# A change to a kernel

A Trainium2 kernel in raw Bass. Each change is traced through the code before it is run; then its result is given, and at the end why.

## The inputs

From the reference program:

~~~python
D_MODEL = 1024
BATCH = 1
SEQ = 512
DEPTH = 2
GRID_W = 64
CTX_LEN = 256
D_MIX = D_MODEL
HEAD_DIM = 64
POOL_GROUPS = 4
POOL_WINDOWS = (2, 4, 8, 16)
POOL_DIM = D_MIX // 4
POOL_GROUP_DIM = POOL_DIM // POOL_GROUPS
NA_HEADS = (D_MIX - POOL_DIM) // 2 // HEAD_DIM
NA_DIM = NA_HEADS * HEAD_DIM
NA_KH = 8
NA_KW = 16
RET_HEADS = (D_MIX - POOL_DIM - NA_DIM) // HEAD_DIM
RET_DIM = RET_HEADS * HEAD_DIM
RET_CHUNK = 128
D_FF = 2816
CONV_W = 3
ROPE_BASE = 10000.0
ROT_QUARTER = HEAD_DIM // 4
EPS = 1e-6
NEG_INF = -1e30
IN_SIZES = (POOL_DIM, NA_DIM, NA_DIM, NA_DIM, RET_DIM, RET_DIM, RET_DIM, RET_DIM)
IN_DIM = sum(IN_SIZES)
SPLIT_POINTS = tuple(int(s) for s in np.cumsum(IN_SIZES)[:-1])
DEPTH_2 = 1
MEM_TOKENS = 256
MLA_HEADS = 8
MLA_NOPE = 64
MLA_ROPE = 32
MLA_V = 64
MLA_Q_RANK = 256
MLA_KV_RANK = 128
Q_BLOCK = 128
HY_WIDTH = D_MODEL - MLA_HEADS * MLA_V
HY_ORDER = 2
HY_DIRS = 2
HY_BANDS = 16
HY_EMB = 1 + 2 * HY_BANDS
HY_FFN = 64
HY_TARGET = 1e-2
OFF_Q = 0
def setup_inputs(seed=0):
    out = dict(first_inputs(seed))
    for name, value in second_inputs(seed + 1).items():
        if name != "x":
            out[name + "_2"] = value
    return out
def setup_inputs(seed=0):
    import zlib
    import numpy as np
    out = dict(_drawn_inputs(seed))
    spreads = {}
    factors = {'norm1_g': 3.088,
     'na_rpb': 8.0,
     'ret_gn_g': 7.065,
     'norm2_g': 2.959,
     'conv_b': 2.903,
     'q_norm_g_2': 3.444,
     'hy_freq_2': 5.769,
     'attn_out_g_2': 3.779,
     'hy_out_g_2': 3.539,
     'cross_norm_g_2': 8.0,
     'mem_norm_g_2': 8.0,
     'ffn_norm_g_2': 2.827,
     'b_route_group_2': 23.953,
     'b_route_expert_2': 14.23,
     'final_norm_g_2': 7.795}
    for name, (base, spread) in spreads.items():
        noise = np.random.default_rng([zlib.crc32(name.encode()), seed]).standard_normal(out[name].shape)
        drawn = base * np.exp(spread * noise) if base else spread * noise
        out[name] = __import__('jax').numpy.asarray(drawn.astype(out[name].dtype))
    for name, factor in factors.items():
        out[name] = (out[name] * factor).astype(out[name].dtype)
    return out
~~~

## The kernel

This version passes the check below. Parts that the changes do not touch are left out, as marked.

~~~python
import contextlib
import dataclasses
import math
import numpy as np
import concourse.bass as bass
from concourse import mybir
from concourse.alu_op_type import AluOpType as ALU
F32 = mybir.dt.float32
F32R = mybir.dt.float32r
ACT = mybir.ActivationFunctionType
AX = mybir.AxisListType.X
P = 128
D = 1024
KT = D // P
S = 512
# ... lines 16 to 21 left out
HEAD = 64
# ... lines 23 to 27 left out
STRIP = 2048
RING = 3
MLA_HEADS = 8
MEM_HEADS = 4
EXPERTS = 32
# ... lines 33 to 36 left out
NFFT = 2 * S
# ... lines 38 to 46 left out
MQ, MKV, MKR, HY = 0, 2, 3, 4
# ... lines 48 to 78 left out
PLAN = strip_plan()
STRIPS = len(PLAN)
WIDTH = [len(rows) // P * len(cols) for _, rows, cols in PLAN]
# ... lines 82 to 86 left out
    def __init__(self):
        self.at, self.n = {}, 0
    def add(self, name, count):
        self.at[name] = self.n
# ... lines 91 to 160 left out
        first = q < 80
# ... lines 162 to 168 left out
    weight = np.where(low == 0, 1.0, 2.0) / NFFT
    cos, sin = np.cos(angle(n, low)) * weight, np.sin(angle(n, low)) * weight
# ... lines 171 to 194 left out
    earlier = p < np.arange(P)[None, :]
# ... lines 196 to 224 left out
    both = np.concatenate([x[name][0].reshape(EXPERTS, KT, P, 256) for name in ("w_gate_2", "w_up_2")], axis=3)
# ... lines 226 to 241 left out
class Signal:
    def __init__(self, nc, name):
        self.sem = nc.alloc_semaphore(name)
        self.base = self.n = 0
    def up(self, by=1):
        self.n += by
        return self.sem
    def at(self, k):
        return self.base + k
    def now(self):
        return self.base + self.n
# ... lines 253 to 255 left out
def settle(engine, instruction, signal):
    instruction.then_inc(signal.up(), 1)
    engine.wait_ge(signal.sem, signal.now())
class Unit:
    def __init__(self, need, weight, tiles, partitions, width, rows=None, first=0, onto=False, carry=False):
        self.need, self.weight, self.tiles, self.rows, self.onto, self.carry = need, weight, tiles, rows, onto, carry
        self.partitions, self.width, self.first = partitions, width, first
        self.pieces = [(a, b) for a, b in ((first, min(first + width, 512)), (512, first + width)) if a < b]
class Deferred:
    def __init__(self, b, l, which, need_ctx, squares, rstd, rooms, stream_first=False):
        self.b, self.l, self.which = b, l, which
        self.first = 0 if need_ctx else CTX
# ... lines 268 to 276 left out
    def high(self, act, k):
        room = self.rooms[k][1]
        for a, z, to, s in self.segments:
            act.activation(self.b.rounded(room[:, to:to + z - a]), self.b.h[:, k, a:z], ACT.Identity,
                           scale=self.b.gains[:, self.l, s, self.which, k:k + 1])
        return act.activation(self.b.rounded(room[:, self.width:self.width + 2]), self.shift(k), ACT.Copy)
    def low(self, dve, k):
        b, (low, high) = self.b, self.rooms[k]
# ... lines 285 to 289 left out
    def square(self, act, k):
# ... lines 291 to 293 left out
        dst = self.squares[0] if k == 0 else self.squares[1 + (k - 1) % 3]
        act.activation(dst, self.b.h[:, k, 0:self.width], ACT.Square).then_inc(squared.up(), 1)
# ... lines 296 to 321 left out
    def root(self, act, area):
        summed, rooted = self.b.sig("summed"), self.b.sig("rooted")
        act.wait_ge(summed.sem, summed.at(1))
        act.activation(self.rstd, area[:, 0:self.width], ACT.Sqrt, scale=1.0 / D, bias=EPS).then_inc(rooted.up(), 1)
# ... lines 326 to 343 left out
class FilterFeatures:
    def __init__(self, b):
        self.b = b
        self.h = tiles_in(S, b.big[:, 16384:17408])
        b.features = self.h[1]
        self.steps = b.h[0:64, 0:2, S:T]
        self.done, self.ready, self.sined = b.sig("features_done"), b.sig("reduced"), b.sig("sined")
# ... lines 351 to 358 left out
    def on_vector(self, dve, i):
# ... lines 360 to 362 left out
        if i in (2, 5):
            n = i // 5
            value = self.h[n][0:64, :]
            dve.wait_ge(self.done.sem, self.done.at(n + 1))
            settle(dve, dve.tensor_scalar(value, b.bank(1 + 2 * n)[0:64, :], b.v("hy_f", n)[0:64, :], b.v("hy_f", 2 + n)[0:64, :], ALU.add, ALU.mult), vstep)
            b.sine(dve, value.rearrange("p (a c) -> p a c", a=2), self.steps, vstep).then_inc(self.ready.up(), 1)
    def on_scalar(self, act, i):
# ... lines 370 to 373 left out
            act.activation(decay, decay, ACT.Abs)
        if i in (3, 6):
# ... lines 376 to 381 stand in the diff
        self.b, self.rooms, self.totals, self.passing, self.rstd, self.first_rstd = b, rooms, totals, passing, rstd, first_rstd
        self.areas = [b.bank(6), b.bank(7)]
    def high(self, act, k):
        return act.activation(self.b.rounded(self.rooms[k][1]), self.b.x[:, k, :], ACT.Identity, scale=self.b.both_gains[:, k:k + 1])
    def low(self, dve, k):
        low, high = self.rooms[k]
        return dve.scalar_tensor_tensor(out=self.b.rounded(low), in0=self.b.x[:, k, :], scalar=self.b.both_gains[:, k:k + 1],
                                        in1=self.b.rounded(high).bitcast(F32), op0=ALU.mult, op1=ALU.subtract)
    def prepare(self, dve, k):
        pass
    def on_scalar(self, act):
        b = self.b
        squared, added, varied, rooted = b.sig("squared"), b.sig("squares_added"), b.sig("varied"), b.sig("rooted")
        for n in range(2 * KT):
# ... lines 396 to 398 left out
            dst = self.totals[which] if k == 0 else self.passing[which]
            act.activation(dst, b.x[:, k, :], ACT.Square, scale=b.v("final_g", k) if which else 1.0).then_inc(squared.up(), 1)
# ... lines 401 to 425 left out
        settle(dve, dve.scalar_tensor_tensor(out=self.rstd, in0=self.areas[1], scalar=1.0 / D, in1=self.rstd, op0=ALU.mult, op1=ALU.add), varied)
# ... lines 427 to 432 left out
class OutputNorm:
    offset = 0
    def __init__(self, b, rooms, root):
        self.b, self.rooms, self.root = b, rooms, root
# ... lines 437 to 455 left out
class MemoryNorm:
    offset = 0
    def __init__(self, b, rooms, memory, squares, rstd, token_rstd):
        self.b, self.rooms, self.memory, self.squares, self.rstd, self.token_rstd = b, rooms, memory, squares, rstd, token_rstd
        self.areas = [b.bank(7, 256), b.bank(6)]
        self.token_area = b.bank(7)[:, 256:258]
# ... lines 462 to 464 left out
    def high(self, act, k):
        value, gain = self.of(k)
        return act.activation(self.b.rounded(self.rooms[k][1]), value, ACT.Identity, scale=gain)
    def low(self, dve, k):
        (value, gain), (low, high) = self.of(k), self.rooms[k]
# ... lines 470 to 503 left out
class ModulationProducts:
    def __init__(self, b, first, count, bank, partial, resident=None, turn=1):
        self.b, self.first, self.count, self.partial, self.resident = b, first, count, partial, resident
        assert count <= 16
        self.partial_ps, self.sums_ps = bank[:, 0:256], bank[:, 256:512]
        self.copied, self.summed, self.turn = b.sig("partial_copied"), b.sig("partial_summed"), turn
# ... lines 510 to 516 left out
        at = 2 * n
# ... lines 518 to 527 left out
    def copy(self, act):
        act.wait_ge(self.b.done.sem, self.end)
        act.activation(self.partial, self.partial_ps, ACT.Copy).then_inc(self.copied.up(), 1)
# ... lines 531 to 535 left out
    def finish(self, dve, gained=None):
        b, vstep = self.b, self.b.sig("vector_step")
        dve.wait_ge(self.summed.sem, self.summed.at(self.turn))
        ps = self.sums_ps[:, 0:64].rearrange("p (t n s) -> p n t s", t=2, s=2)
# ... lines 540 to 553 left out
class Builder:
    def __init__(self, nc, t, out):
# ... lines 556 to 558 left out
        def alloc(name, cols, twin=False):
            at = (nc.sbuf_base + 31) // 32 * 32
            area = nc.alloc_sbuf_tensor(name, [P, cols], F32)[:, :]
# ... lines 562 to 566 left out
        self.xn = alloc("xn", KT * (T + 2), twin=True)
        self.big = alloc("big", 17664, twin=True)
        self.ring = alloc("ring", (RING + 2) * STRIP, twin=True)
        self.high = [self.ring[:, (RING + i) * STRIP:(RING + i + 1) * STRIP] for i in range(2)]
# ... lines 571 to 575 left out
        self.work = alloc("work", 10872, twin=True)
        self.ps = nc.alloc_psum_tensor("ps", [P, 4096], F32)[:, :]
        self.ident = self.base[:, 0:P]
# ... lines 579 to 582 left out
        self.earlier = self.base[:, 3 * P + 10:4 * P + 10]
# ... lines 584 to 592 left out
        self.ahead = self.turn = 0
        self.freed_at = []
        self.ramp, self.ramp_landed = self.work[:, 9728:10370], nc.alloc_semaphore("ramp_landed")
        self.hyena_landed = nc.alloc_semaphore("hyena_landed")
        self.landed = [nc.alloc_semaphore(f"strip_landed_{i}") for i in range(RING)]
        self.done = self.sig("product_done")
        self.joined = None
    def sig(self, name):
        if name not in self.signals:
            self.signals[name] = Signal(self.nc, name)
        return self.signals[name]
    @contextlib.contextmanager
    def stage(self):
        if self.joined:
            yield self.joined
        else:
            with self.nc.Block(no_gpsimd_drain=True) as block:
                yield block
        for s in self.signals.values():
            s.close()
# ... lines 613 to 618 left out
    def v(self, name, i=0, n=1):
        a = VEC[name] + i
        return self.vec[:, a:a + n]
    def bank(self, b, width=512, rows=P, first=0):
        return self.ps[first:first + rows, b * 512:b * 512 + width]
    def keep_multiplying(self, pe, area, count):
        for _ in range(count):
            pe.matmul(area, self.ones, self.base[:, 0:area.shape[1]], start=True, stop=True)
    def load_strips(self, sp, most=RING):
        self.load_strips_until(sp, min(len(self.freed_at) + most, STRIPS))
# ... lines 629 to 640 left out
    def rounded(self, area):
        return self.twins[area.tensor.name][:, area.offset:area.offset + area.shape[1]]
    def split_high(self, act, value, high):
        return act.activation(self.rounded(high), value, ACT.Copy)
    def high_of(self, n):
        return self.high[(n + self.turn) % 2][:, 0:WIDTH[n]]
    def split_ahead(self, count, first=None):
        views = []
        first = len(self.freed_at) if first is None else first
# ... lines 650 to 652 left out
        self.ahead = count
        return views
    def high_ahead(self, act, views):
        strip_high = self.sig("strip_high")
        for n, value, high in views:
            self.split_high(act, self.strip(act, n), high).then_inc(strip_high.up(), 1)
    def low_ahead(self, dve, views):
        strip_high = self.sig("strip_high")
        for j, (n, value, high) in enumerate(views):
            dve.wait_ge(strip_high.sem, strip_high.at(j + 1))
            self.split_low(dve, value, high)
# ... lines 664 to 669 left out
    def split_low(self, dve, value, high):
        return dve.tensor_tensor(self.rounded(value), value, self.rounded(high).bitcast(F32), ALU.subtract)
    def strips_freed(self, count):
        self.freed_at += [self.done.now()] * count
# ... lines 674 to 677 left out
            def _(act):
                for dst, src in items:
                    act.dma_start(dst, src).then_inc(landed.up(16), 16)
                act.wait_ge(landed.sem, landed.now())
        done, taken = self.done, self.sig("taken_by_vector")
    def project(self, units, strips, finish, sources, banks_each=1, prefetch=None, deferred=None, add=None, gpsimd=None,
                early=None, following_strip=False, loads=None, following_halves=False, after=None, beside=None, tiles_ahead=0, waiting=(0, 0),
                add_from=0, late=range(0), arrive=None, release=None):
        first = len(self.freed_at)
        done, taken = self.done, self.sig("taken_by_vector")
        tile_high, tile_low = self.sig("tile_high"), self.sig("tile_low")
        strip_high, strip_low = self.sig("strip_high"), self.sig("strip_low")
        slots = 8 // banks_each
        ahead, self.ahead = self.ahead, 0
        last_unit = {s: i for i, u in enumerate(units) for s in u.need}
        ends, evicted = [], []
# ... lines 694 to 697 left out
        def place(i):
            a = (i % slots) * banks_each * 512 + units[i].first
            return self.ps[0:units[i].partitions, a:a + units[i].width]
# ... lines 701 to 766 left out
            def _(sp):
                if loads:
                    loads(sp)
                self.load_strips(sp)
                if prefetch:
                    prefetch(sp)
# ... lines 773 to 823 left out
        self.ahead = int(following_strip)
    def attention(self, heads, nq, width, depth, q, k, v, outs, scale, tmp, modulation=None, prefetch=None, ahead=0, normed_pairs=None, paired=None,
                  next_tiles=(), banks=None, arrive=lambda pe, area, n: None):
        nk = width // P
        scored, tk = self.sig("scored"), self.sig("max_taken")
        exped, normed, turned = self.sig("exponentials"), self.sig("normalised"), self.sig("turned")
        copied, valued, stored = self.sig("turned_copied"), self.sig("valued"), self.sig("stored")
        vstep = self.sig("vector_step")
        n_out = len(outs(0))
        units = heads * nq
# ... lines 834 to 844 left out
        views = self.split_ahead(ahead)
# ... lines 846 to 922 left out
            def _(sp):
                if prefetch:
                    prefetch(sp)
                self.load_strips(sp)
# ... lines 927 to 975 left out
                def copy(u):
                    act.wait_ge(turned.sem, turned.at(u + 1))
                    if u >= 4:
                        act.wait_ge(valued.sem, valued.at((u - 4) // group + 1))
                    act.activation(pt[u % 4], tpsum[u % len(tpsum)].rearrange("p (k q) -> p k q", k=nk), ACT.Copy).then_inc(copied.up(), 1)
# ... lines 981 to 1019 left out
        done, evicted, shifted, vstep = self.done, self.sig("taken_by_vector"), self.sig("tile_shifted"), self.sig("vector_step")
        strip_high, strip_low = self.sig("strip_high"), self.sig("strip_low")
# ... lines 1022 to 1025 left out
        finish, add = self.input_finish(0, deferred)
        low_x, high_x = ([self.rounded(r[part]) for r in rooms] for part in (0, 1))
# ... lines 1028 to 1031 left out
        place = lambda i: self.ps[:, i * 1024:(i + 1) * 1024]
        mean_areas = [(self.bank(5), 0, S), (self.bank(7), S, T)]
        ends = []
# ... lines 1035 to 1162 left out
            def _(pool):
                pool.wait_ge(self.edges_landed, 32)
                pool.wait_ge(summed.sem, summed.at(1))
                for n in range(2):
                    pool.wait_ge(shifted.sem, shifted.at(n + 1))
                    self.windows(pool, n, tiles_in(EDGE + S + EDGE + CTX + EDGE, w[:, 6160:6160 + 3 * 792]), True)
                pool.memset(self.bias_rooms[:, 2:4, :, 256:512], 0.0).then_inc(zeroed.up(), 1)
        self.ahead = 1
# ... lines 1171 to 1205 left out
        finish, add = self.input_finish(l, deferred)
        begun = 0 if l else 4
        units = [Unit([(m - begun) // 2], halves(m), range(KT), P, T + 2 if whole[m] else S + 2, first=0 if whole[m] else CTX) for m in range(begun, NPX)]
# ... lines 1209 to 1218 left out
        strip_low, evicted = self.sig("strip_low"), self.sig("taken_by_vector")
# ... lines 1220 to 1252 left out
        for a, b, _ in runs:
# ... lines 1254 to 1263 left out
        values_turned, values_copied, table_landed = self.sig("values_turned"), self.sig("values_copied"), self.sig("table_landed")
        turning = [self.bank(2 + n, 384) for n in range(4)]
        exchange = self.xn[:, 5888:6016]
# ... lines 1267 to 1269 left out
        first, end = (MOD_FIRST, MOD_CONTEXT) if l == 0 else (MOD_SECOND, MOD_STRIPS)
# ... lines 1271 to 1274 left out
        turned, copied, valued, stored = self.sig("turned"), self.sig("turned_copied"), self.sig("valued"), self.sig("stored")
        vstep, zeroed = self.sig("vector_step"), self.sig("zeroed")
        units, ahead = 12, 4
        bias_in = [self.sig(f"bias_landed_{i}") for i in range(ahead)]
        pbuf = [a.rearrange("p (e k) -> p e k", e=2) for a in tiles_in(1024, w[:, 0:3072], self.high[0][:, 0:1024])]
        cos, sin = self.rope_table[:, 0:S], self.rope_table[:, S:2 * S]
        rotated = self.sig("rotated")
# ... lines 1282 to 1338 left out
                def exchange_rows(i):
                    n = 15 + i
                    pe.wait_ge(values_copied.sem, values_copied.at(n - 3))
                    pe.matmul(self.bank(2 + n % 4), exchange, px[:, RQ + i, 0:S], start=True, stop=True).then_inc(values_turned.up(), 1)
# ... lines 1343 to 1383 left out
            def _(sp):
                sp.wait_ge(projected.sem, projected.at(0))
                sp.wait_ge(zeroed.sem, zeroed.at(0))
                for u in range(2, ahead):
                    self.load_bias(sp, l, u)
                sp.dma_start(self.rope_table, self.t["rope"]).then_inc(table_landed.up(16), 16)
                if l == DEPTH - 1:
                    sp.wait_ge(values_turned.sem, values_turned.at(15))
                    self.load_ramp(sp)
                self.load_strips(sp)
            @block.gpsimd
            def _(pool):
                pool.wait_ge(projected.sem, projected.at(0))
                pool.memset(gt[:, 0:2, :, 256:512], 0.0).then_inc(zeroed.up(), 1)
                for u in range(units):
                    pool.wait_ge(inverted.sem, inverted.at(u + 1))
                    for e in range(2):
                        pool.tensor_scalar(pbuf[u % 4][:, e, :], pbuf[u % 4][:, e, :], stat[:, u % 4, 2, e:e + 1], None, ALU.mult).then_inc(normed.up(), 1)
# ... lines 1402 to 1497 left out
        copied, pool_evicted, stored, stepped = self.sig("turned_copied"), self.sig("pool_evicted"), self.sig("stored"), self.sig("vector_step")
# ... lines 1499 to 1899 left out
            def _(sp):
                self.load_strips(sp)
# ... lines 1902 to 2078 left out
    def bigs(self, col, n, width):
        return self.big[:, col:col + n * width].rearrange("p (n t) -> p n t", n=n)
    def xns(self, n, width, col=0):
        return self.xn[:, col:col + n * width].rearrange("p (n t) -> p n t", n=n)
# ... lines 2083 to 2101 left out
    def hyena_filters(self):
# ... lines 2103 to 2117 left out
        with self.stage() as block:
            @block.sync
            def _(sp):
                self.load_transforms(sp)
# ... lines 2122 to 2191 left out
            def _(act):
                for u, (o, t, d) in enumerate(units):
                    if u >= 2:
                        act.wait_ge(multiplied.sem, multiplied.at(u - 1))
                    act.activation(ex[u % 2], decay[:, column(o, d)], ACT.Exp, scale=minus_time[:, t:t + 1]).then_inc(exped.up(), 1)
# ... lines 2197 to 2208 left out
    def second_projection(self):
        p2, norm = self.bigs(0, 16, S), self.pair_norm
# ... lines 2211 to 2240 left out
    def convolve_centre(self, act, i, out):
        src, weight, bias = self.p2[:, HY + i, :], self.v("hy_cw", 12 + i), self.v("hy_cb", i)
# ... lines 2243 to 2252 left out
    def paired_sources(self):
        xn, w = self.xns(KT, S), self.work
# ... lines 2255 to 2259 left out
    def hyena(self):
        p2, u = self.p2, self.xns(4, 3 * S)
# ... lines 2262 to 2265 left out
        done, vstep, conv, turned = self.sig("product_done"), self.sig("vector_step"), self.sig("convolved"), self.sig("turned")
        copied, centre, skip_in = self.sig("copied"), self.sig("centred"), self.sig("inputs_landed")
# ... lines 2268 to 2272 left out
        turns = (0, 1, 2, 3, 8, 9, 4, 5, 10, 11, 6, 7)
        z_turned = turns.index(11) + 1
        y = self.bigs(2048, 8, S)
        folded = [[self.big[:, 6144 + (2 * d + j) * S:6144 + (2 * d + j + 1) * S] for j in range(2)] for d in range(2)]
        kept = [tiles_in(S, self.high[0])[0:4], tiles_in(S, self.big[:, 8192:10240])]
# ... lines 2278 to 2280 left out
        fold_done, filtered, gated = self.sig("folded"), self.sig("filtered"), self.sig("gated")
        skipped, returned, gained = self.sig("skips_weighed"), self.sig("returned"), self.sig("scaled")
        weighed, combined = self.sig("multiplied"), self.sig("combined")
        self.mix = self.bigs(8192, 8, S)
# ... lines 2285 to 2293 stand in the diff
                sp.dma_start(skip, self.t["skip"]).then_inc(skip_in.up(16), 16)
                sp.wait_ge(skipped.sem, skipped.at(8))
# ... lines 2296 to 2301 stand in the diff
                    m, sp = order[o][n], self.spectra[:, o]
                    dve.wait_ge(done.sem, done.at(8 * o + 2 * n + 2))
# ... lines 2304 to 2309 left out
                def gate(o, j):
# ... lines 2311 to 2316 left out
                    dve.wait_ge(vstep.sem, vstep.now() - 1)
                    dve.tensor_tensor(near, near, other, ALU.add).then_inc(vstep.up(), 1)
                    dve.wait_ge(vstep.sem, vstep.now() - 1)
                    dve.tensor_tensor(far, far, other, ALU.subtract).then_inc(vstep.up(), 1)
                    for t, tile in ((j, near), (j + 2, far)):
                        dve.wait_ge(vstep.sem, vstep.now() - (t == j))
                        dve.tensor_tensor(z[t], tile, u[:, t, o * S:(o + 1) * S], ALU.mult).then_inc(gated.up(), 1)
# ... lines 2324 to 2326 left out
                dve.wait_ge(copied.sem, copied.at(z_turned))
# ... lines 2328 to 2330 left out
                for o in range(2):
                    for n in range(4):
                        weigh(o, n)
                    for n in (2, 3):
# ... lines 2335 to 2337 left out
                        dve.tensor_tensor(y[:, 4 + m, :], y[:, 4 + m, :], tmp[2 * n + 1], ALU.add).then_inc(filtered.up(), 1)
                    if o == 1:
                        for n, tiles in enumerate(latent):
                            dve.wait_ge(rooted.sem, rooted.at(n + 1))
                            for m in tiles:
# ... lines 2343 to 2361 stand in the diff
                    if i >= CONVOLVED_AHEAD:
                        pe.wait_ge(conv.sem, conv.at(i - CONVOLVED_AHEAD + 1))
                    if n >= 4:
                        pe.wait_ge(copied.sem, copied.at(n - 3))
                    src = cv[i % 4] if i >= CONVOLVED_AHEAD else p2[:, HY + i, :]
                    for t in range(4):
                        mm = pe.transpose(self.bank(n % 4)[:, t * P:(t + 1) * P], src[:, t * P:(t + 1) * P], self.ident)
                    mm.then_inc(turned.up(), 1)
                self.keep_multiplying(pe, self.bank(7), 2)
# ... lines 2371 to 2373 left out
                for o in range(2):
# ... lines 2375 to 2382 left out
                    for n, m in enumerate(order[o]):
                        if o == 0 and n == 2:
                            pe.wait_ge(copied.sem, copied.at(12))
# ... lines 2386 to 2394 left out
                    for n, m in enumerate(order[o]):
                        if n < 2:
                            pe.wait_ge(combined.sem, combined.at(2 * o + n + 1))
                        else:
                            pe.wait_ge(filtered.sem, filtered.at(2 * o + n - 1))
# ... lines 2400 to 2406 left out
                        if n == 0:
                            pe.wait_ge(weighed.sem, weighed.at(4 * o + 3))
                            if o == 0:
                                pe.wait_ge(squared.sem, squared.at(3))
                                for i, tiles in enumerate(latent):
                                    for t in tiles:
                                        mm = pe.matmul(self.bank(i), self.ones, latent_squares[t], start=t == tiles[0], stop=t == tiles[-1])
# ... lines 2414 to 2431 stand in the diff
                    self.convolve_centre(act, i, cv[i % 4]).then_inc(centre.up(), 1)
                for n, i in enumerate(turns):
                    act.wait_ge(turned.sem, turned.at(n + 1))
                    act.activation(u[:, :, i * P:(i + 1) * P], self.bank(n % 4).rearrange("p (t c) -> p t c", t=4), ACT.Copy).then_inc(copied.up(), 1)
                for m in latents:
                    act.activation(latent_squares[m], p2[:, m, :], ACT.Square).then_inc(squared.up(), 1)
                act.wait_ge(summed.sem, summed.at(1))
                for n in range(2):
                    act.activation(latent_rstd[n], self.bank(n), ACT.Abs_reciprocal_sqrt, scale=1.0 / (len(latent[n]) * P), bias=EPS).then_inc(rooted.up(), 1)
                act.wait_ge(gated.sem, gated.at(4))
                self.high_ahead(act, views)
                for i, m in enumerate(latents):
# ... lines 2444 to 2461 stand in the diff
                for o in range(2):
# ... lines 2463 to 2470 left out
                        pool.tensor_tensor(y[:, 4 + m, :], y[:, 4 + m, :], tmp[2 * n + 1], ALU.add).then_inc(combined.up(), 1)
# ... lines 2472 to 2572 stand in the diff
            next_tiles=[(10 + 4 * i, 1, mix[:, 4 + i, :], room) for i, room in enumerate(self.hyena_high())],
            normed_pairs=NormedPairs(lambda p: mix[:, p, :], tiles_in(S, self.work[:, 6144:7168]), self.work[:, 7168:7680]))
    def hyena_high(self):
        return tiles_in(S, self.work[:, 8448:10496])
    def load_memory(self, sp):
        self.memory, self.memory_landed = self.bigs(0, KT, 256), self.nc.alloc_semaphore("memory_landed")
        sp.dma_start(self.memory, self.t["memory"]).then_inc(self.memory_landed, 16)
    def mixed_projection(self):
        mix, w = self.mix, self.work
# ... lines 2582 to 2584 left out
        rooms = list(zip([mix[:, k, :] for k in (4, 5, 6, 7, 0, 1, 2, 3)], self.hyena_high() + tiles_in(S, w[:, 0:4 * S])))
# ... lines 2586 to 2592 left out
        def square(act, i):
# ... lines 2594 to 2596 left out
            src, total, passes = (self.memory, self.memory_squares, memory_passing) if i < KT else (self.x, self.stream_squares, passing)
            if m >= 4:
                act.wait_ge(added.sem, added.at(i // KT * 7 + m - 3))
            act.activation(total if m == 0 else passes[(m - 1) % 3], src[:, m, :], ACT.Square).then_inc(squared.up(), 1)
# ... lines 2601 to 2606 left out
        def add_squares(pool):
            for i in range(2 * KT):
                m = i % KT
                total, passes = (self.memory_squares, memory_passing) if i < KT else (self.stream_squares, passing)
# ... lines 2611 to 2616 left out
    def memory_sources(self):
        xn, w = self.xns(KT, S), self.work
# ... lines 2619 to 2621 left out
    def memory_attention(self):
# ... lines 2623 to 2625 left out
        units, dst = [], []
# ... lines 2627 to 2647 left out
        self.attention(
# ... lines 2649 to 2653 left out
            scale=1.0 / 16, tmp=self.work, prefetch=self.sparse.load_beside_attention, ahead=2,
# ... lines 2655 to 2661 left out
        def prefetch(sp):
            for dst, src in ((self.route_weights, self.t["route"]), (self.counting, self.t["counting"]), (self.last_gain, self.t["last_gain"])):
                sp.dma_start(dst, src).then_inc(landed.up(16), 16)
# ... lines 2665 to 2690 left out
    def route(self):
# ... lines 2692 to 2702 left out
        e_in, one_1, one_2, rest, weight = take(4, 8), take(4, 8), take(4, 8), take(4, 8), take(4, 8)
        self.comb, chosen_1, chosen_2, chosen, ranked_at = take(4, 32), take(4, 32), take(4, 32), take(4, 32), take(4, 32)
        comb = self.comb
        top, total, v1, v2, p1, p2, m, rstd = (take(4) for _ in range(8))
# ... lines 2707 to 2874 left out
            def _(sp):
                sp.wait_ge(projected.sem, projected.at(0))
                self.sparse.load_beside_routing(sp)
                for t in (0, 2):
                    sp.wait_ge(token_copied.sem, token_copied.at(t + 1))
                    store_tokens(sp, t)
# ... lines 2881 to 2887 left out
            def _(sp):
                with sp.If(flag(sp) == 0):
                    sparse.sync(sp)
                    finish.sync(sp)
                with sp.Else():
                    dense.sync(sp)
                    finish.sync(sp)
            @block.tensor
            def _(pe):
                with pe.If(flag(pe) == 0):
                    sparse.tensor(pe)
                    finish.tensor(pe)
                with pe.Else():
                    dense.tensor(pe)
                    finish.tensor(pe)
            @block.scalar
            def _(act):
                with act.If(flag(act) == 0):
                    sparse.scalar(act)
                    finish.scalar(act)
                with act.Else():
                    dense.scalar(act)
                    finish.scalar(act)
            @block.vector
            def _(dve):
                with dve.If(flag(dve) == 0):
                    sparse.vector(dve)
                    finish.vector(dve)
                with dve.Else():
                    dense.vector(dve)
                    finish.vector(dve)
            @block.gpsimd
            def _(pool):
                with pool.If(flag(pool) == 0):
                    sparse.gpsimd(pool)
                    finish.gpsimd(pool)
                with pool.Else():
                    dense.gpsimd(pool)
                    finish.gpsimd(pool)
# ... lines 2927 to 2950 left out
    def __init__(self, b):
        self.b = b
        self.rows = b.big[:, 8192:16384].rearrange("p (e t c) -> p e t c", e=2, t=4)
        self.y = b.xn[:, 0:4 * D].rearrange("p (t c) -> p t c", t=4)
        self.squares = [b.big[:, i * D:(i + 1) * D] for i in range(2)]
        self.total, self.root = b.small[:, 0:4], b.small[:, 4:8]
        self.paired, self.spread, self.summed, self.squared = b.sig("rows_added"), b.sig("valued"), b.sig("summed"), b.sig("squared")
        self.rooted, self.inverted, self.normalised, self.out_stored = b.sig("rooted"), b.sig("vector_step"), b.sig("normalised"), b.sig("outputs_stored")
# ... lines 2959 to 3133 left out
class SparseExperts:
    pairs = EXPERTS // 2
    def __init__(self, b):
# ... lines 3137 to 3153 left out
        self.stored = [nc.alloc_semaphore(f"rows_stored_{i}") for i in range(2)]
# ... lines 3155 to 3310 left out
~~~

## The check

Each version is built for the chip and then run in the instruction-level simulator with its race detector on. The run must end, and the outputs must be finite and agree with the reference within bounds. A version can fail by a data race, a semaphore race, a deadlock, NaN or inf, wrong values, a read of memory that it has not written, or a refusal by the build. The simulator fills memory that was never written with NaN and refuses most reads of bytes that still belong to an earlier tile.

## Change 1, to the kernel above

~~~diff
--- before.py
+++ after.py
@@ -376,6 +376,80 @@
             n = i // 6
             act.wait_ge(self.ready.sem, self.ready.at(n + 1))
             act.activation(self.h[n][0:64, :], self.h[n][0:64, :], ACT.Sin).then_inc(self.sined.up(), 1)
+class LatentInputs:
+    def __init__(self, b, copied_before, turned, all_turned, gated):
+        self.b, self.first = b, len(b.freed_at)
+        b.latent_inputs = self
+        self.copied_before, self.turned, self.all_turned, self.gated = copied_before, turned, all_turned, gated
+        self.done, self.copied, self.exchanged = b.done, b.sig("copied"), b.sig("rows_exchanged")
+        self.sines_taken, self.cosines_taken, self.rotated = b.sig("sines_taken"), b.sig("cosines_taken"), b.sig("rotated")
+        self.units = [(kind, h) for h in range(MLA_HEADS) for kind in "qk"] + [("v", t) for t in range(4)]
+        self.ends = []
+        table = b.latent_table
+        self.cos, self.sin, self.exchange = table[:, 0:S], table[:, S:2 * S], table[:, 2 * S:2 * S + P]
+        self.sines = [b.work[0:96, 3 * S + i * S:3 * S + (i + 1) * S] for i in range(2)]
+        self.high_w = [b.rounded(b.high_of(self.first + s)) for s in range(2)]
+        self.low_w = [b.rounded(b.ring[:, (self.first + s) % RING * STRIP:(self.first + s) % RING * STRIP + WIDTH[self.first + s]]) for s in range(2)]
+        self.high_x = [b.rounded(a) for a in b.latent_high]
+        self.low_x = [b.rounded(b.p2[:, m, :]) for m in (MQ, MQ + 1, MKV)]
+    def q(self, h):
+        return self.b.big[:, 12288 + h * S:12288 + (h + 1) * S]
+    def k(self, h):
+        room = (0, 3, 6, 9, 1, 4, 7, 10)[h]
+        return self.b.xn[:, room * S:(room + 1) * S]
+    def v(self, t):
+        return self.b.xn[:, (3 * t + 2) * S:(3 * t + 3) * S]
+    def place(self, n):
+        kind, h = self.units[n]
+        return self.b.bank(4 + n % 3)[0:{"q": 96, "k": 64, "v": P}[kind], :]
+    def turned_tile(self, turn):
+        return self.q(turn - 1)[0:96, :] if turn else self.b.p2[0:96, MKR, :]
+    def product(self, pe, n):
+        kind, h = self.units[n]
+        if n >= 3:
+            pe.wait_ge(self.copied.sem, self.copied.at(self.copied_before + n - 2))
+        passes = [(self.high_w, self.low_x), (self.high_w, self.high_x), (self.low_w, self.high_x)]
+        for i, (w, x) in enumerate(passes):
+            if kind == "q":
+                for j in range(2):
+                    weight = w[0].rearrange("p (k c) -> p k c", k=2)[:, j, h * 96:(h + 1) * 96]
+                    mm = pe.matmul(self.place(n), weight, x[j], start=i == 0 and j == 0, stop=i == 2 and j == 1)
+            elif kind == "k":
+                mm = pe.matmul(self.place(n), w[1][:, h * 64:(h + 1) * 64], x[2], start=i == 0, stop=i == 2)
+            else:
+                mm = pe.matmul(self.place(n), x[2][:, h * P:(h + 1) * P], w[1][:, 512:1024], start=i == 0, stop=i == 2)
+        mm.then_inc(self.done.up(), 1)
+        self.ends.append(self.done.now())
+        if (kind, h) in (("q", MLA_HEADS - 1), ("v", 3)):
+            self.b.strips_freed(1)
+    def exchange_rows(self, pe, turn):
+        if turn >= 1:
+            pe.wait_ge(self.copied.sem, self.copied.at(self.copied_before + 2 * turn - 1))
+            pe.wait_ge(self.sines_taken.sem, self.sines_taken.at(turn))
+        pe.matmul(self.b.bank(7)[0:96, :], self.exchange[0:96, 0:96], self.turned_tile(turn), start=True, stop=True).then_inc(self.exchanged.up(), 1)
+    def copy(self, act, n):
+        kind, h = self.units[n]
+        act.wait_ge(self.done.sem, self.ends[n])
+        if kind == "k" and h == 4:
+            act.wait_ge(self.gated.sem, self.gated.at(8))
+        if (kind, h) == ("v", 0):
+            act.wait_ge(self.turned.sem, self.turned.at(self.all_turned))
+        dst = {"q": lambda: self.q(h)[0:96, :], "k": lambda: self.k(h)[0:64, :], "v": lambda: self.v(h)}[kind]()
+        act.activation(dst, self.place(n), ACT.Copy).then_inc(self.copied.up(), 1)
+    def multiply_cosines(self, pool, turn):
+        tile = self.turned_tile(turn)
+        pool.wait_ge(self.exchanged.sem, self.exchanged.at(turn + 1))
+        pool.tensor_tensor(tile, tile, self.cos[0:96, :], ALU.mult).then_inc(self.cosines_taken.up(), 1)
+    def rotate(self, dve, turn):
+        tile, sines = self.turned_tile(turn), self.sines[turn % 2]
+        dve.wait_ge(self.exchanged.sem, self.exchanged.at(turn + 1))
+        settle(dve, dve.tensor_tensor(sines, self.b.bank(7)[0:96, :], self.sin[0:96, :], ALU.mult), self.sines_taken)
+        dve.wait_ge(self.cosines_taken.sem, self.cosines_taken.at(turn + 1))
+        dve.tensor_tensor(tile, tile, sines, ALU.add).then_inc(self.rotated.up(), 1)
+        if turn == 1:
+            dve.wait_ge(self.rotated.sem, self.rotated.at(1))
+        if turn >= 1:
+            dve.tensor_copy(self.k(turn - 1)[64:96, :], self.b.p2[64:96, MKR, :])
 class PairNorm:
     offset = 0
     def __init__(self, b, rooms, totals, passing, rstd, first_rstd):
@@ -2285,9 +2359,12 @@
         gated_at = {0: 1, 2: 2, 1: 3, 3: 4}
         ss, rs = self.small[:, 0:4], self.small[:, 4:8]
         views = self.split_ahead(2)
+        self.ahead = 0
+        strip_high, strip_low = self.sig("strip_high"), self.sig("strip_low")
         next_high, lows_made, table_landed = self.sig("next_high"), self.sig("low_parts_made"), self.sig("table_landed")
         self.latent_high = tiles_in(S, self.work[:, 0:3 * S])
         self.latent_table = self.work[:, 8192:9344]
+        latent_inputs = LatentInputs(self, len(turns), turned, len(turns) + 4, gated)
         with self.stage() as block:
             @block.sync
             def _(sp):
@@ -2296,6 +2373,7 @@
                 sp.wait_ge(gained.sem, gained.at(3))
                 sp.dma_start(self.latent_table, self.t["rope96"]).then_inc(table_landed.up(16), 16)
                 sp.wait_ge(table_landed.sem, table_landed.at(16))
+                self.load_strips(sp)
             @block.vector
             def _(dve):
                 def weigh(o, n):
@@ -2343,19 +2421,26 @@
                                 gain = self.v("q_g", m - MQ) if m != MKV else self.v("kv_g")
                                 dve.scalar_tensor_tensor(out=p2[:, m, :], in0=p2[:, m, :], scalar=gain, in1=latent_rstd[n],
                                                          op0=ALU.mult, op1=ALU.mult).then_inc(gained.up(), 1)
+                        dve.wait_ge(strip_high.sem, strip_high.at(2))
+                        for _, value, high in views:
+                            self.split_low(dve, value, high).then_inc(strip_low.up(), 1)
                     for j in range(2):
                         gate(o, j)
                         if o == 0:
                             dve.wait_ge(gated.sem, gated.at(2 * j + 2))
                             for d, op in ((0, ALU.add), (1, ALU.subtract)):
                                 dve.tensor_tensor(folded[d][j], z[j], z[j + 2], op).then_inc(fold_done.up(), 1)
-                self.low_ahead(dve, views)
+                dve.wait_ge(table_landed.sem, table_landed.at(16))
+                latent_inputs.rotate(dve, 0)
                 dve.wait_ge(rooted.sem, rooted.at(4))
                 dve.tensor_scalar(z[3], z[3], rs[:, 3:4], None, ALU.mult).then_inc(normed.up(), 1)
+                latent_inputs.rotate(dve, 1)
                 for i in (1, 3):
                     dve.wait_ge(turned.sem, turned.at(12 + i + 1))
-                    dve.tensor_scalar(self.mix[:, 4 + i, 0:256], self.bank(4 + i)[:, 0:256], self.v("hyout_g", i), None, ALU.mult)
-                    dve.tensor_scalar(self.mix[:, 4 + i, 256:512], self.bank(4 + i)[:, 256:512][:, ::-1], self.v("hyout_g", i), None, ALU.mult)
+                    dve.tensor_scalar(self.mix[:, 4 + i, 0:256], self.bank(i)[:, 0:256], self.v("hyout_g", i), None, ALU.mult)
+                    dve.tensor_scalar(self.mix[:, 4 + i, 256:512], self.bank(i)[:, 256:512][:, ::-1], self.v("hyout_g", i), None, ALU.mult)
+                for turn in range(2, MLA_HEADS + 1):
+                    latent_inputs.rotate(dve, turn)
             @block.tensor
             def _(pe):
                 for n, i in enumerate(turns):
@@ -2414,18 +2499,33 @@
                                 mm.then_inc(summed.up(), 1)
                             else:
                                 self.keep_multiplying(pe, self.bank(4), 3)
-                self.keep_multiplying(pe, self.bank(4), 11)
+                pe.wait_ge(filtered.sem, filtered.at(4))
+                pe.wait_ge(strip_low.sem, strip_low.at(2))
+                pe.wait_ge(lows_made.sem, lows_made.at(3))
+                pe.wait_ge(gained.sem, gained.at(3))
+                pe.wait_ge(table_landed.sem, table_landed.at(16))
+                latent_inputs.exchange_rows(pe, 0)
+                for n in range(6):
+                    latent_inputs.product(pe, n)
                 pe.wait_ge(normed.sem, normed.at(2))
                 for i in range(4):
                     for t in (0, 2):
-                        pe.transpose(self.bank(4 + i)[:, t * P:(t + 1) * P], z[t][:, i * P:(i + 1) * P], self.ident)
-                self.keep_multiplying(pe, self.bank(0), 3)
+                        pe.transpose(self.bank(i)[:, t * P:(t + 1) * P], z[t][:, i * P:(i + 1) * P], self.ident)
+                latent_inputs.exchange_rows(pe, 1)
+                for n in range(6, 8):
+                    latent_inputs.product(pe, n)
                 pe.wait_ge(normed.sem, normed.at(4))
                 for i in range(4):
                     for t in (1, 3):
-                        mm = pe.transpose(self.bank(4 + i)[:, t * P:(t + 1) * P], z[t][:, i * P:(i + 1) * P], self.ident)
+                        mm = pe.transpose(self.bank(i)[:, t * P:(t + 1) * P], z[t][:, i * P:(i + 1) * P], self.ident)
                     mm.then_inc(turned.up(), 1)
-                self.keep_multiplying(pe, self.bank(0), 4)
+                for n in range(8, 20):
+                    if n % 2 == 0 or n >= 16:
+                        turn = n // 2 - 2 if n < 16 else n - 10
+                        if turn <= MLA_HEADS:
+                            latent_inputs.exchange_rows(pe, turn)
+                    latent_inputs.product(pe, n)
+                self.keep_multiplying(pe, self.bank(0), 3)
             @block.scalar
             def _(act):
                 for i in range(CONVOLVED_AHEAD, 12):
@@ -2444,18 +2544,26 @@
                     act.wait_ge(gained.sem, gained.at(i + 1))
                     self.split_high(act, p2[:, m, :], self.latent_high[i]).then_inc(next_high.up(), 1)
                 for j in range(2):
+                    for n in (2 * j, 2 * j + 1) if j == 0 else (3, 4):
+                        latent_inputs.copy(act, n)
                     for n, t in enumerate((j, j + 2)):
                         act.wait_ge(gated.sem, gated.at(4 + gated_at[t]))
                         act.activation(tmp[t], z[t], ACT.Square, accum_out=ss[:, 2 * j + n:2 * j + n + 1]).then_inc(squared.up(), 1)
                     act.wait_ge(squared.sem, squared.at(5 + 2 * j))
                     act.activation(rs[:, 2 * j:2 * j + 2], ss[:, 2 * j:2 * j + 2], ACT.Abs_reciprocal_sqrt, scale=1.0 / S, bias=EPS).then_inc(rooted.up(), 1)
+                    latent_inputs.copy(act, 2 if j == 0 else 5)
                     act.wait_ge(rooted.sem, rooted.at(3 + j))
                     for n, t in enumerate((0, 2) if j == 0 else (1,)):
                         act.activation(z[t], z[t], ACT.Copy, scale=rs[:, 2 * j + n:2 * j + n + 1]).then_inc(normed.up(), 1)
+                for n in range(6, 8):
+                    latent_inputs.copy(act, n)
                 for i in (0, 2):
                     act.wait_ge(turned.sem, turned.at(12 + i + 1))
-                    act.activation(self.mix[:, 4 + i, 0:256], self.bank(4 + i)[:, 0:256], ACT.Copy, scale=self.v("hyout_g", i))
-                    act.activation(self.mix[:, 4 + i, 256:512], self.bank(4 + i)[:, 256:512][:, ::-1], ACT.Copy, scale=self.v("hyout_g", i))
+                    act.activation(self.mix[:, 4 + i, 0:256], self.bank(i)[:, 0:256], ACT.Copy, scale=self.v("hyout_g", i))
+                    act.activation(self.mix[:, 4 + i, 256:512], self.bank(i)[:, 256:512][:, ::-1], ACT.Copy, scale=self.v("hyout_g", i))
+                    latent_inputs.copy(act, 8 + i // 2)
+                for n in range(10, 20):
+                    latent_inputs.copy(act, n)
             @block.gpsimd
             def _(pool):
                 pool.wait_ge(skip_in.sem, skip_in.at(16))
@@ -2472,101 +2580,18 @@
                 for i, m in enumerate(latents):
                     pool.wait_ge(next_high.sem, next_high.at(i + 1))
                     settle(pool, self.split_low(pool, p2[:, m, :], self.latent_high[i]), lows_made)
-    def latent_queries_and_keys(self, q, kk, v):
-        p2, table = self.p2, self.latent_table
-        r = slice(0, 96)
-        cos, sin, exchange = table[:, 0:S], table[:, S:2 * S], table[:, 2 * S:2 * S + P]
-        sines = [self.work[r, 3 * S + i * S:3 * S + (i + 1) * S] for i in range(2)]
-        first, self.ahead = len(self.freed_at), 0
-        high_w = [self.rounded(self.high_of(first + s)) for s in range(2)]
-        low_w = [self.rounded(self.ring[:, (first + s) % RING * STRIP:(first + s) % RING * STRIP + WIDTH[first + s]]) for s in range(2)]
-        high_x = [self.rounded(a) for a in self.latent_high]
-        low_x = [self.rounded(p2[:, m, :]) for m in (MQ, MQ + 1, MKV)]
-        passes = [(high_w, low_x), (high_w, high_x), (low_w, high_x)]
-        units = [(kind, h) for h in range(MLA_HEADS) for kind in "qk"] + [("v", t) for t in range(4)]
-        dst = {"q": lambda h: q[r, h, :], "k": lambda h: kk[0:64, h, :], "v": lambda t: v[:, t, :]}
-        turned_tiles = [p2[r, MKR, :]] + [q[r, h, :] for h in range(MLA_HEADS)]
-        done, copied, exchanged = self.done, self.sig("copied"), self.sig("rows_exchanged")
-        sines_taken, cosines_taken, rotated = self.sig("sines_taken"), self.sig("cosines_taken"), self.sig("rotated")
-        ends = []
-        def place(n):
-            return self.bank(n % 5)[0:{"q": 96, "k": 64, "v": P}[units[n][0]], :]
-        with self.stage() as block:
-            @block.tensor
-            def _(pe):
-                def product(n):
-                    kind, h = units[n]
-                    if n >= 5:
-                        pe.wait_ge(copied.sem, copied.at(n - 4))
-                    for i, (w, x) in enumerate(passes):
-                        if kind == "q":
-                            for j in range(2):
-                                weight = w[0].rearrange("p (k c) -> p k c", k=2)[:, j, h * 96:(h + 1) * 96]
-                                mm = pe.matmul(place(n), weight, x[j], start=i == 0 and j == 0, stop=i == 2 and j == 1)
-                        elif kind == "k":
-                            mm = pe.matmul(place(n), w[1][:, h * 64:(h + 1) * 64], x[2], start=i == 0, stop=i == 2)
-                        else:
-                            mm = pe.matmul(place(n), x[2][:, h * P:(h + 1) * P], w[1][:, 512:1024], start=i == 0, stop=i == 2)
-                    mm.then_inc(done.up(), 1)
-                    ends.append(done.now())
-                def exchange_rows(s):
-                    if s >= 1:
-                        pe.wait_ge(copied.sem, copied.at(2 * s - 1))
-                    if s >= 3:
-                        pe.wait_ge(sines_taken.sem, sines_taken.at(s - 2))
-                    pe.matmul(self.bank(5 + s % 3)[r, :], exchange[r, r], turned_tiles[s], start=True, stop=True).then_inc(exchanged.up(), 1)
-                exchange_rows(0)
-                for h in range(MLA_HEADS):
-                    product(2 * h)
-                    if h == MLA_HEADS - 1:
-                        self.strips_freed(1)
-                    product(2 * h + 1)
-                    if h >= 1:
-                        exchange_rows(h)
-                product(16)
-                exchange_rows(MLA_HEADS)
-                for n in range(17, 20):
-                    product(n)
-                self.strips_freed(1)
-                pe.wait_ge(sines_taken.sem, sines_taken.at(7))
-                self.keep_multiplying(pe, self.bank(5), 2)
-            @block.sync
-            def _(sp):
-                self.load_strips(sp)
-            @block.scalar
-            def _(act):
-                for n, (kind, h) in enumerate(units):
-                    act.wait_ge(done.sem, ends[n])
-                    act.activation(dst[kind](h), place(n), ACT.Copy).then_inc(copied.up(), 1)
-            @block.gpsimd
-            def _(pool):
-                for s, tile in enumerate(turned_tiles):
-                    pool.wait_ge(exchanged.sem, exchanged.at(s + 1))
-                    pool.tensor_tensor(tile, tile, cos[r, :], ALU.mult).then_inc(cosines_taken.up(), 1)
-            @block.vector
-            def _(dve):
-                for s, tile in enumerate(turned_tiles):
-                    dve.wait_ge(exchanged.sem, exchanged.at(s + 1))
-                    settle(dve, dve.tensor_tensor(sines[s % 2], self.bank(5 + s % 3)[r, :], sin[r, :], ALU.mult), sines_taken)
-                    dve.wait_ge(cosines_taken.sem, cosines_taken.at(s + 1))
-                    dve.tensor_tensor(tile, tile, sines[s % 2], ALU.add).then_inc(rotated.up(), 1)
-                    if s >= 1:
-                        if s == 1:
-                            dve.wait_ge(rotated.sem, rotated.at(1))
-                        dve.tensor_copy(kk[64:96, s - 1, :], p2[64:96, MKR, :])
+                pool.wait_ge(table_landed.sem, table_landed.at(16))
+                for turn in range(MLA_HEADS + 1):
+                    latent_inputs.multiply_cosines(pool, turn)
     def latent_attention(self):
-        mix = self.mix
-        q = self.bigs(12288, MLA_HEADS, S)
-        kk = self.xns(MLA_HEADS, S)
-        v = self.xns(4, S, 4096)
-        self.latent_queries_and_keys(q, kk, v)
+        mix, inputs = self.mix, self.latent_inputs
         def rows(h):
             return slice(64 * (h % 2), 64 * (h % 2) + 64)
         self.attention(
             MLA_HEADS, 4, S, 1,
-            q=lambda h, i: [q[0:96, h, i * P:(i + 1) * P]],
-            k=lambda h: [[(0, S, kk[0:96, h, :])]],
-            v=lambda h, j, n: v[:, j, h * 64:(h + 1) * 64],
+            q=lambda h, i: [inputs.q(h)[0:96, i * P:(i + 1) * P]],
+            k=lambda h: [[(0, S, inputs.k(h)[0:96, :])]],
+            v=lambda h, j, n: inputs.v(j)[:, h * 64:(h + 1) * 64],
             outs=lambda h: [mix[rows(h), h // 2, :]],
             scale=96 ** -0.5, tmp=self.work, prefetch=self.load_memory, ahead=2,
             paired=Paired(lambda p: mix[:, p, :]),
~~~

### Trace

1. Hunks in order.
 - `LatentInputs` is new. Products go to `bank(4 + n % 3)` and exchanges to `bank(7)`. Sines are in work 1536:2560, q in big 12288:16384, k and v in rooms of `xn`. Signals are `copied`, `rows_exchanged`, `sines_taken`, `cosines_taken`, `rotated`.
 - `hyena` setup sets `self.ahead = 0` and creates the object with 12 earlier copies and 16 turns.
 - sync adds `load_strips`.
 - vector moves `split_low` before the o=1 gates and adds rotations; the final reads go from `bank(4 + i)` to `bank(i)`.
 - tensor puts products and exchanges among the transposes and moves the transposes from `bank(4 + i)` to `bank(i)`.
 - scalar adds 20 copies; gpsimd adds 9 cosine multiplies.
 - The separate stage `latent_queries_and_keys` goes; attention reads through the object.

2. Product slots. Units 0, 1, 2 use banks 4, 5, 6, and unit 3 returns to bank 4. `if n >= 3` waits `copied_before + n - 2`: n=3 waits 13, the copy of unit 0; n=10 waits 20, the copy of unit 7; n=19 waits 29, the copy of unit 16. Each is the unit that held the bank last. ScalarE emits copies in order 0,1,2,3,4,5,6,7,8,9,10..19, so the counts name the right units.

3. Are banks 4 to 7 free at the first product? `pe.wait_ge(filtered.sem, filtered.at(4))` covers VectorE's final filter additions. `keep_multiplying(pe, self.bank(4), 11)` stood here before without that wait. The forward bank map is left out, so only bank 4 is directly shown free; the added wait orders VectorE's preceding weighing work.

4. Bank 7. Turn t waits `copied_before + 2 * turn - 1`, which is the copy of unit 2(t-1) = q(t-1), and `sines_taken.at(turn)`, raised once VectorE has read the previous exchange. Turns are issued as 0, 1, then n=8→2, 10→3, 12→4, 14→5, 16→6, 17→7, 18→8; n=19 gives 9 and is skipped. Nine exchanges match nine rotations and nine cosine multiplies.

5. Rotation data order. The exchange matmul reads the tile before GpSimd overwrites it, because `multiply_cosines` waits `exchanged.at(turn + 1)`. VectorE adds after `cosines_taken`. Sine buffers alternate; the add of turn t-2 and the write of turn t share VectorE, and the exchange chain plus `settle` on turn t-1 lies between. The Trainium skill says VectorE is strict FIFO, so the waited `sines_taken` increment of turn t-1 covers the older add too. The copy to `k(...)[64:96]` waits `rotated.at(1)`, the rotated shared key. That closes.

6. `xn` rooms. u has three 512-column rooms per t. k(0..3) take rooms 0,3,6,9, the o=0 factors, and ScalarE has passed `gated.at(4)` before any copy. k(4..7) take the o=1 factors, and `gated.at(8)` guards h=4. v takes the third rooms, guarded by `turned.at(16)`. Whether z lives there is on a left-out line, but the guard fits that use.

7. Do the interleaved queues deadlock? ScalarE copies 0, 1, 2 need products 0 to 2, which wait on nothing later. Product 5 waits copy 2, which precedes normed 1 and 2. Exchange 1 needs sines 1, made by rotate 0 after the gates. Exchange 2 needs rotate 1, placed before VectorE's `turned` waits. Exchange 3 needs rotate 2, after turned 16, which TensorE has already raised. VectorE's new `strip_high.at(2)` wait is met by `high_ahead`, which needs gated 4 from o=0 and its strips landed. No cycle.

8. Operands. GpSimd multiplies SBUF tiles only. `rotate` reads one PSUM input. ScalarE evacuates PSUM to fp32. `ends` is filled in the tensor block, which is traced before the scalar block. All legal.

9. The moved transposes: are banks 0 to 3 free? New order: `pe.wait_ge(normed.sem, normed.at(2))`, then `pe.transpose(self.bank(i)[:, t * P:(t + 1) * P], ...)` for i=0..3, t=0,2. Normed 2 follows squares on `gated.at(4 + gated_at[t])` with t=0 and 2, i.e. gated 5 and 6. Those belong to gate(1, 0). gate(1, 1) raises gated 7 and 8, and TensorE has not waited for it.

10. Where does gate(1, 1) read the o=1 inverse products? The opening lines of `gate` are left out, so the banks come by exclusion. ScalarE's printed stream evacuates nothing for them: it goes from `rooted` to `gated.at(4)`, then splits and squares. GpSimd and DMA cannot read PSUM. So VectorE takes them in `gate`, the later lines using `other` with `near` and `far`. In the passing code TensorE wrote banks 4 to 7 after only normed 2, and `keep_multiplying(pe, self.bank(0), 3)` wrote bank 0 before normed 4. Nothing there waited for gate(1, 1). As that code passes the race detector, gate(1, 1) reads none of banks 0, 4, 5, 6, 7. It therefore reads within banks 1 to 3.

11. Could an added wait order gate(1, 1) before the transposes? The TensorE waits before them are `filtered` 4, `strip_low` 2, `lows_made` 3, `gained` 3, `table_landed`, and `copied` 13 to 15 through product 5. `strip_low` is raised before the o=1 gates; copies 0 to 2 precede normed 2 on ScalarE. `sines_taken.at(1)`, which does follow the gates on VectorE, is first awaited in `exchange_rows(pe, 1)`, after this transpose loop. `normed.at(4)` is later still. Nothing orders them.

12. Bytes. The transposes of t=0 and 2 write columns 0:128 and 256:384 of every bank 0 to 3, while gate tiles are 512 fp32 wide, one whole bank. The overlap is real. The PSUM page of the Trainium skill also makes any TensorE write beside a VectorE read of the same bank and quadrant a collision, not an arbitrated wait. If the transpose wins, gate values are wrong as well.

13. Remaining places. The final reads of `bank(i)` follow `turned`, so they close. `load_strips` is traced before the new frees and so loads fewer strips; attention loads again. The earlier lifetimes of big 12288:16384 and work 1536:2560 are left out.

14. Weighing. The slot and rotation counts close. The unguarded access is the first transpose batch, somewhere within banks 1 to 3, against gate(1, 1) on VectorE, where the old destination avoided the conflict. The deduction leans on left-out gate lines, but the exclusion is tight. The forecast is a data race on PSUM.

Verdict before the run: it fails with a data race (chance of passing: 24 in 100).

### Result

The version failed with a data race.

~~~text
PsumBankConflict: PSUM bank conflict (core 0): PE WRITE(ps) and the earlier DVE READ(ps) both use PSUM bank 2, partitions 0-31, and nothing orders them: the earlier instruction is DVE instruction #1657 and engine PE is only synchronized with DVE instructions through #1655.
Prior Instruction I-17140 : DVE TensorTensor out=[dt.float32@big_set+9728:[[17664, 128], [1, 512]]] in=[dt.float32@ps_set+1024:[[4096, 128], [1, 512]], dt.float32@big_set+9728:[[17664, 128], [1, 512]]] op=AluOpType.add  update:S[vector_step]++1
Current Instruction I-17421 :  PE Matmult out=[dt.float32@ps_set+1024:[[4096, 128], [1, 128]]] in=[dt.float32@base_set:[[558, 128], [1, 128]], dt.float32@xn_set+1280:[[6160, 128], [1, 128]]] start_tensor_calc=True stop_tensor_calc=True is_transpose=True tile_size=(128, 128) tile_position=(0, 0) 
~~~

## Trying a fix

Steps 9 to 11 found it: the message's PE write is the `t=0`, `i=2` transpose into bank 2, and DVE #1657 is an add in `gate(1, 1)`, past #1655. Waiting for `gated` 8 before the moved transposes covers banks 0 to 3.

~~~diff
--- before.py
+++ after.py
@@ -2509,4 +2509,5 @@
                     latent_inputs.product(pe, n)
                 pe.wait_ge(normed.sem, normed.at(2))
+                pe.wait_ge(gated.sem, gated.at(8))
                 for i in range(4):
                     for t in (0, 2):
~~~

The eighth `gated` increment follows every bank read of `gate(1, 1)` on VectorE, so all four destination banks are released. The gates precede the first rotation and need no later TensorE work, so no cycle appears. The count is the full total of eight. The remaining risk is a fault further on that the first one hid, likely in the unprinted lifetimes of `tmp` or big 12288:16384, which now receive earlier writes. Chance of passing: 80 in 100.

The patched version passed the check.

The pass confirms that `gated.at(8)` cures the reported conflict; the patched version was not run on a chip. TensorE gives up overlapping the first transposes with the end of `gate(1, 1)`. Issuing `exchange_rows(pe, 1)` before them would likely order them too, since it waits for `sines_taken.at(1)`; that was not tried. The opening lines of `gate`, which set `near`, `far` and `other`, are left out, so placing DVE #1657 in `gate(1, 1)` is a deduction: `normed.at(2)` covers VectorE through `gated` 6, the end of `gate(1, 0)`, and the added wait covers the two increments after it.

## Why change 1 failed

The deciding rule is the one on the Trainium skill's page "PSUM — Partial Sum Buffer": two engines that use one bank and quadrant must be ordered, whatever columns they touch. Before the change, the batch's destinations, banks 4 to 7, kept it away from the banks that the last gate reads. A chip would be harmed if the accesses overlapped: the page reports `PSUM_COLLISION` and wrong read data. Not run on a chip.

The trace in hindsight. The trace's forecast was right, by the real cause. Steps 9 to 11 decided it.

Step 10 rested on left-out lines of `gate` and found its banks by exclusion, "within banks 1 to 3". The message agrees, and its VectorE read of PSUM bears out that VectorE takes the inverse products.

One side step is wrong: step 3 credits the added `filtered.at(4)` with new ordering, but TensorE's loop already waits for `filtered.at(2 * o + n - 1)`, which is 4 at o = 1 and n = 3, before the place where `keep_multiplying` stood. The forecast did not rest on it.

Step 6's doubt whether `z` lives in the third rooms is settled for `z[0]`: the transpose's input for i=2 starts at column 1024 + 2 × 128 of `xn`. Steps 3 and 13 leave bank ownership and earlier lifetimes on left-out lines; the patched version's pass shows no simulator fault there.

To carry over. When a change moves TensorE output to other PSUM banks, list the last access, read or write, that each other engine makes to each new bank, and check that a wait before the first write covers it. A wait that readies only the matmul's inputs may stop one gate short.
